# A change to a kernel

A Trainium2 kernel in Tile. Each change is traced through the code before it is run; then its result is given, and at the end why.

## The inputs

From the reference program:

~~~python
D_MODEL = 1024
BATCH = 1
SEQ = 1024
DEPTH = 2
N_MIXERS = 4
GROUP_WIDTH = D_MODEL // N_MIXERS
HEAD_DIM = 64
N_GROUP_HEADS = GROUP_WIDTH // HEAD_DIM
D_FF = 4 * D_MODEL
N_MOD = 6
RMS_EPS = 1e-6
NEG_INF = -1e30
ROPE_THETA = 500000.0
ROPE_DIM = HEAD_DIM // 4
CONV_WIDTH = 3
CMP_BLOCK = 32
CMP_STRIDE = 16
CMP_HIDDEN = 2 * HEAD_DIM
SLC_BLOCK = 64
N_SLC = 16
N_INIT_BLOCKS = 1
N_LOCAL_BLOCKS = 2
FORCE_BONUS = 1e4
WINDOW = 512
Q_BLOCK = 128
N_BRANCH = 3
GLA_DK = HEAD_DIM // 2
GLA_DV = HEAD_DIM
GLA_RANK = 16
GLA_TAU = 16.0
GLA_CHUNK = 64
GMLP_CHUNK = 128
GMLP_DIM = GROUP_WIDTH // N_GROUP_HEADS
SPLIT_SIZES = (
    GROUP_WIDTH, GROUP_WIDTH, GROUP_WIDTH,
    GROUP_WIDTH, 2 * N_BRANCH * HEAD_DIM, N_BRANCH * N_GROUP_HEADS,
    N_GROUP_HEADS * GLA_DK, N_GROUP_HEADS * GLA_DK,
    N_GROUP_HEADS * GLA_DV, N_GROUP_HEADS * GLA_DV, GLA_RANK,
    GROUP_WIDTH, GROUP_WIDTH,
)
D_IN_PROJ = sum(SPLIT_SIZES)
kernel_name = 'hybrid_parallel_group_block'
def setup_inputs(seed: int = 0) -> dict:
    key = jax.random.key(seed)
    ks = jax.random.split(key, 20)
    nrm = lambda k, shape, s: jax.random.normal(k, shape, jnp.float32) * s
    positions = (jax.random.randint(ks[2], (BATCH, 1), 0, SEQ, dtype=jnp.int32)
                 + jnp.arange(SEQ, dtype=jnp.int32)[None, :])
    return {
        'x': nrm(ks[0], (BATCH, SEQ, D_MODEL), 1.0),
        'c': nrm(ks[1], (BATCH, D_MODEL), 1.0),
        'positions': positions,
        'w_in': nrm(ks[3], (DEPTH, D_MODEL, D_IN_PROJ), D_MODEL ** -0.5),
        'conv_w': nrm(ks[4], (DEPTH, CONV_WIDTH, GROUP_WIDTH), CONV_WIDTH ** -0.5),
        'cmp_pos': nrm(ks[5], (DEPTH, 2, CMP_BLOCK, HEAD_DIM), 0.1),
        'cmp_w1': nrm(ks[6], (DEPTH, 2, CMP_BLOCK * HEAD_DIM, CMP_HIDDEN), (CMP_BLOCK * HEAD_DIM) ** -0.5),
        'cmp_w2': nrm(ks[7], (DEPTH, 2, CMP_HIDDEN, HEAD_DIM), CMP_HIDDEN ** -0.5),
        'gla_gate_w2': nrm(ks[8], (DEPTH, GLA_RANK, N_GROUP_HEADS * GLA_DK), GLA_RANK ** -0.5),
        'gla_gate_b': nrm(ks[9], (DEPTH, N_GROUP_HEADS * GLA_DK), 0.1),
        'gmlp_ws': nrm(ks[10], (DEPTH, N_GROUP_HEADS, GMLP_CHUNK, GMLP_CHUNK), 0.5 * GMLP_CHUNK ** -0.5),
        'gmlp_b': 1.0 + nrm(ks[11], (DEPTH, N_GROUP_HEADS, GMLP_CHUNK), 0.1),
        'grp_gain': 1.0 + nrm(ks[12], (DEPTH, D_MODEL), 0.1),
        'w_o': nrm(ks[13], (DEPTH, D_MODEL, D_MODEL), D_MODEL ** -0.5),
        'norm_g': 1.0 + nrm(ks[14], (DEPTH, 4, D_MODEL), 0.1),
        'w_mod': nrm(ks[15], (DEPTH, D_MODEL, N_MOD * D_MODEL), D_MODEL ** -0.5),
        'b_mod': nrm(ks[16], (DEPTH, N_MOD * D_MODEL), 0.02),
        'w_up': nrm(ks[17], (DEPTH, D_MODEL, D_FF), D_MODEL ** -0.5),
        'w_down': nrm(ks[18], (DEPTH, D_FF, D_MODEL), D_FF ** -0.5),
    }
def setup_inputs(seed=0):
    import zlib
    import numpy as np
    out = dict(_drawn_inputs(seed))
    spreads = {}
    factors = {'cmp_pos': 3.356}
    for name, (base, spread) in spreads.items():
        noise = np.random.default_rng([zlib.crc32(name.encode()), seed]).standard_normal(out[name].shape)
        drawn = base * np.exp(spread * noise) if base else spread * noise
        out[name] = __import__('jax').numpy.asarray(drawn.astype(out[name].dtype))
    for name, factor in factors.items():
        out[name] = (out[name] * factor).astype(out[name].dtype)
    return out
~~~

## The kernel

This version passes the check below. Parts that the changes do not touch are left out, as marked.

~~~python
from contextlib import ExitStack
import concourse.bass as bass
import concourse.tile as tile
from concourse import mybir
from concourse._compat import with_exitstack
F32 = mybir.dt.float32
F32R = mybir.dt.float32r
I32 = mybir.dt.int32
AF = mybir.ActivationFunctionType
ALU = mybir.AluOpType
AX = mybir.AxisListType.X
PSUM = bass.MemoryType.PSUM
DRAM = bass.MemoryType.DRAM
DEPTH = 2
T = 512
LATER = {(0, 0): 0, (0, 1): 800, (1, 0): 800, (1, 1): 800}
TT = ("mm", "mm", "t")
NEG = -1e30
EPS = 1e-6
G = 4
NGRP = 32 // G
SHUF = list(range(8, 16)) + list(range(8)) + list(range(16, 32))
TWO_PI = 6.283185307179586
MAGIC = 12582912.0
SIN_C = [1.0 / 6227020800, -1.0 / 39916800, 1.0 / 362880, -1.0 / 5040, 1.0 / 120, -1.0 / 6]
COS_C = [1.0 / 479001600, -1.0 / 3628800, 1.0 / 40320, -1.0 / 720, 1.0 / 24, -1.0 / 2]
# ... lines 27 to 30 left out
def trunk_kernel(ctx, tc, xT, c, pos, freq, sel, w_in, conv_w, cmp_pos, cmp_w1, cmp_w2,
# ... lines 32 to 35 left out
    V, A, P, PE = nc.vector, nc.scalar, nc.gpsimd, nc.tensor
    dma = nc.sync.dma_start
    def pool(name, bufs=1, **k):
        return ctx.enter_context(tc.tile_pool(name=name, bufs=bufs, **k))
    def region(name, side="left"):
        return tc.tile_pool(name=name, bufs=1, reuse_waits="tile", side=side)
    const = pool("const")
    hp = pool("h")
    work = pool("work")
    dram = pool("dram", space=DRAM)
    psum = pool("psum", space=PSUM)
    def ps(tag, shape=(128, 512)):
        return psum.tile(list(shape), F32, name="ps_" + tag, tag=tag,
                         bufs={"mm": 2, "ff": 2, "s": 2, "t": 1, "pv": 1}[tag])
    def nt():
        return work.tile([128, T], F32, name="nt", tag="nt", bufs=3)
    def otile():
        return work.tile([128, T], F32, name="of", tag="of", bufs=6)
    def htile():
        return hp.tile([128, T], F32R, name="h", tag="h", bufs=32)
    A.preload_act_table_set("natural_log_exp_and_others")
    ident = const.tile([128, 128], F32, name="ident")
    ones = const.tile([128, 128], F32, name="ones")
    bones = const.tile([128, 128], F32, name="bones")
    tri = const.tile([128, 128], F32, name="tri")
    cm = const.tile([128, 512], F32, name="cm")
    fm = const.tile([128, 128], F32, name="fm")
    cmpm = const.tile([128, 88], F32, name="cmpm")
    eps = const.tile([128, 1], F32, name="eps")
    V.memset(eps, EPS)
    V.memset(ones, 1.0)
    P.affine_select(out=ident, in_=ones, pattern=[[1, 128]], compare_op=ALU.is_equal,
                    fill=0.0, base=0, channel_multiplier=-1)
# ... lines 69 to 71 left out
    P.affine_select(out=tri, in_=bones, pattern=[[1, 128]], compare_op=ALU.is_ge,
                    fill=0.0, base=0, channel_multiplier=-1)
    V.memset(cm, 0.0)
    P.affine_select(out=fm, in_=cm[:, 0:128], pattern=[[1, 128]], compare_op=ALU.is_gt,
                    fill=NEG, base=0, channel_multiplier=-1)
    P.affine_select(out=cmpm, in_=cm[:, 0:88], pattern=[[-16, 88]], compare_op=ALU.is_ge,
                    fill=NEG, base=881, channel_multiplier=1)
    P.affine_select(out=cm[:, 384:512], in_=cm[:, 384:512], pattern=[[-1, 128]],
                    compare_op=ALU.is_ge, fill=NEG, base=0, channel_multiplier=1)
    par = []
    for l in range(DEPTH):
        d = {}
        for name, shape in (("ng", [128, 4, 8]), ("bmod", [128, 48]), ("conv", [128, 3, 2]),
                            ("gain", [128, 8]), ("mod", [128, 6, 8]),
                            ("A1", [128, 8]), ("G1", [128, 8]), ("A2", [128, 8]), ("G2", [128, 8])):
            d[name] = const.tile(shape, F32, name=f"{name}{l}")
        par.append(d)
    def load_params(l, names, load=dma):
        src = {"ng": norm_g, "bmod": b_mod, "conv": conv_w, "gain": gains}
        for n in names:
            load(out=par[l][n], in_=src[n][l])
    KS = const.tile([128, 1024], F32R, name="KS")
    KW = const.tile([128, 1024], F32R, name="KW")
    VS = const.tile([128, 8, 128], F32R, name="VS")
    VW = const.tile([128, 8, 128], F32R, name="VW")
    KC = const.tile([128, 2, 64], F32, name="KC")
    VC = const.tile([64, 128], F32R, name="VC")
    conv_halo = const.tile([128, 2, 2], F32, name="conv_halo")
    cmp_halo = const.tile([128, 2, 16], F32, name="cmp_halo")
    posb = [const.tile([128, 2, 1], F32, name=f"posb{l}") for l in range(DEPTH)]
    sel4 = const.tile([128, 32], F32, name="sel4")
    V.tensor_tensor(out=sel4, in0=ident[:, 0:32], in1=ident[:, 32:64], op=ALU.add)
    for q in (2, 3):
        V.tensor_tensor(out=sel4, in0=sel4, in1=ident[:, 32 * q:32 * q + 32], op=ALU.add)
    st_carry = const.tile([128, 64], F32, name="st_carry")
    V.memset(KC, 0.0)
    def sub(out, a, b):
        V.tensor_tensor(out=out, in0=a, in1=b, op=ALU.subtract)
    def mul(out, a, b, eng=V):
        eng.tensor_tensor(out=out, in0=a, in1=b, op=ALU.mult)
    def add(out, a, b, eng=V):
        eng.tensor_tensor(out=out, in0=a, in1=b, op=ALU.add)
    def stt(out, a, s, b, op0, op1):
        V.scalar_tensor_tensor(out=out, in0=a, scalar=s, in1=b, op0=op0, op1=op1)
    def load(tile, src):
        dma(out=tile, in_=src)
        return tile
    def logsig(out, x, tmp):
        A.activation(tmp, x, AF.Abs)
        A.activation(tmp, tmp, AF.Exp, scale=-1.0)
        A.activation(tmp, tmp, AF.Ln, bias=1.0)
        stt(out, x, 0.0, tmp, ALU.min, ALU.subtract)
    RAWB = {"a": 3, "f": 5, "b": 3}
    HLB = {"a": 4, "f": 6, "b": 4}
    lane_pool = {"a": work}
    def wraw(lane, src, shape):
        raw = lane_pool[lane].tile(shape, F32, name="raw_" + lane, tag="raw_" + lane, bufs=RAWB[lane])
        dma(out=raw, in_=src)
        return raw
    def wtile(lane, shape):
        return lane_pool[lane].tile(shape, F32R, name="w_" + lane, tag="w_" + lane, bufs=HLB[lane])
    def wunit(lane, src, shape):
        raw = wraw(lane, src, shape)
        hi = wtile(lane, shape)
        A.copy(hi, raw)
        lo = wtile(lane, shape)
        sub(lo, raw, hi.bitcast(F32))
        return hi, lo
    beside = {}
    def mm3(ps_ap, wh, wl, xh, xl, start, stop):
        PE.matmul(ps_ap, wh, xh, start=start, stop=False)
        PE.matmul(ps_ap, wh, xl, start=False, stop=False)
        PE.matmul(ps_ap, wl, xh, start=False, stop=stop)
    def gemm(ps_ap, lane, src, h, order=(0, 1, 2, 3, 4, 5, 6, 7)):
        for kh in (order[0] // 4, order[4] // 4):
            hi, lo = wunit(lane, src[:, 4 * kh:4 * kh + 4, :], [128, 4, 128])
            if lane in beside:
                next(beside[lane], None)
            for kk in order:
                if kk // 4 == kh:
                    k = kk % 4
                    mm3(ps_ap, hi[:, k, :], lo[:, k, :], h[kk][0], h[kk][1],
                        kk == order[0], kk == order[7])
    def rms_R(tiles, inv_n, pt="t", cs=slice(0, T), mk=nt):
        acc = mk()[:, cs]
        A.activation(acc, tiles[0][:, cs], AF.Square)
        for t in tiles[1:]:
            sq = mk()[:, cs]
            A.activation(sq, t[:, cs], AF.Square)
            add(acc, acc, sq)
        p = ps(pt)[:, cs]
        with tc.high_priority(offset=400):
            PE.matmul(p, ones, acc, start=True, stop=True)
            return rstd(p, inv_n, mk()[:, cs])
    def rstd(p, inv_n, R):
        A.activation(R, p, AF.Ln, bias=eps, scale=inv_n)
        A.activation(R, R, AF.Exp, scale=-0.5)
        return R
    def make_h(xt, R, Ac, shc):
        h = []
        for k in range(8):
            t = nt()
            stt(t, xt[k], Ac[:, k:k + 1], R, ALU.mult, ALU.mult)
            hi, lo = htile(), htile()
            A.activation(hi, t, AF.Identity, bias=shc[:, k:k + 1])
            stt(lo, t, shc[:, k:k + 1], hi.bitcast(F32), ALU.add, ALU.subtract)
            h.append((hi, lo))
        return h
    def group_out(y, pt, gain):
        R = rms_R(y, 1.0 / 256, pt)
        for k in range(2):
            stt(y[k], y[k], gain[:, k:k + 1], R, ALU.mult, ALU.mult)
        return y
    def split(t):
        hi, lo = htile(), htile()
        A.copy(hi, t)
        sub(lo, t, hi.bitcast(F32))
        return hi, lo
    def residual(y, Gc, R, xo, xnew, cs=slice(0, T)):
        for k in range(8):
            yk = y[k][:, cs]
            stt(yk, yk, Gc[:, k:k + 1], R, ALU.mult, ALU.mult)
            add(yk, yk, xo(k)[:, cs])
            dma(out=xnew[:, k, cs], in_=yk)
    cond = const.tile([128, 1024], F32, name="cond")
    def mod_dot(l, j, k, mk, acc):
        raw = mk(w_mod[l, 8 * j + k], [128, 1024])
        V.tensor_tensor_reduce(out=raw, in0=raw, in1=cond, scale=1.0, scalar=0.0,
                               op0=ALU.mult, op1=ALU.add, accum_out=acc)
    def mod_half(l, j, k, mk):
        mp = work.tile([128, 2], F32, name="mp", tag="mp", bufs=4)
        for kh in range(2):
            raw = mk(w_mod[l, 8 * j + k, :, kh * T:kh * T + T], [128, T])
            V.tensor_tensor_reduce(out=raw, in0=raw, in1=cond[:, kh * T:kh * T + T], scale=1.0, scalar=0.0,
                                   op0=ALU.mult, op1=ALU.add, accum_out=mp[:, kh:kh + 1])
        stt(par[l]["mod"][:, j, k:k + 1], mp[:, 0:1], mp[:, 1:2], par[l]["bmod"][:, 8 * j + k:8 * j + k + 1],
            ALU.add, ALU.add)
    def mod_scale(l, j, ks):
        d = par[l]
        m = d["mod"][:, j, ks]
        if j in (1, 4):
            stt(d["A1" if j == 1 else "A2"][:, ks], m, 1.0, d["ng"][:, 0 if j == 1 else 2, ks],
                ALU.add, ALU.mult)
        if j in (2, 5):
            mul(d["G1" if j == 2 else "G2"][:, ks], m, d["ng"][:, 1 if j == 2 else 3, ks])
    EARLY = (10, 17, 18, 19, 20, 21)
    def start():
        d = par[0]
        early = {}
        with region("kw", "right") as kw, region("rp") as rp, region("su") as su:
            def mk(src, shape):
                t = su.tile(shape, F32, name="mw", tag="mw", bufs=6)
                dma(out=t, in_=src)
                return t
            def wload(n, kh):
                raw = kw.tile([128, 4, 128], F32, name="raw_k", tag="raw_k", bufs=6)
                dma(out=raw, in_=w_in[0, n, :, 4 * kh:4 * kh + 4, :])
                return raw
            def wsplit(raw):
                hi, lo = (hp.tile([128, 4, 128], F32R, name="w_k", tag="h", bufs=32) for _ in range(2))
                A.copy(hi, raw)
                P.tensor_tensor(out=lo, in0=raw, in1=hi.bitcast(F32), op=ALU.subtract)
                return hi, lo
            def mload(k):
                return [mk(w_mod[0, 8 * j + k], [128, 1024]) for j in (0, 1)]
            halves = [slice(hf * T, hf * T + T) for hf in range(2)]
            for c_ in halves:
                dma(out=cond[:, c_], in_=c[:, c_].to_broadcast([128, T]))
            load_params(0, ("ng", "bmod"), P.dma_start)
            small = rope_loads(rp)
            mws = {0: mload(0)}
            xt = load_x(0)
            raws = [wload(n, 0) for n in EARLY]
            mws[1] = mload(1)
            for c_ in halves:
                t1, t2 = (su.tile([128, T], F32, name="ct", tag="ct", bufs=4) for _ in range(2))
                logsig(t2, cond[:, c_], t1)
                A.activation(t2, t2, AF.Exp)
                mul(cond[:, c_], cond[:, c_], t2)
            p = ps("t")
            for k in range(8):
                sq = nt()
                A.activation(sq, xt[k], AF.Square)
                PE.matmul(p, ones, sq, start=k == 0, stop=k == 7)
            R = rstd(p, 1.0 / 1024, su.tile([128, T], F32, name="R0"))
            ws = {n: wsplit(r) for n, r in zip(EARLY, raws)}
            for k in range(8):
                mul(xt[k], xt[k], R, eng=P)
            bm = d["bmod"].rearrange("p (j k) -> p j k", k=8)
            hs = []
            for k in range(8):
                ma = work.tile([128, 2, 1], F32, name="ma", tag="ma", bufs=4)
                for j, raw in enumerate(mws.pop(k)):
                    V.tensor_tensor_reduce(out=raw, in0=raw, in1=cond, scale=1.0, scalar=0.0,
                                           op0=ALU.mult, op1=ALU.add, accum_out=ma[:, j, :])
                add(d["mod"][:, 0:2, k:k + 1], ma, bm[:, 0:2, k:k + 1])
                mod_scale(0, 1, slice(k, k + 1))
                if k + 2 < 8:
                    mws[k + 2] = mload(k + 2)
                if k == 1:
                    raws = [wload(n, 1) for n in EARLY]
                t = nt()
                A.activation(t, xt[k], AF.Identity, scale=d["A1"][:, k:k + 1], bias=d["mod"][:, 0, k:k + 1])
                hs.append(split(t))
                for i, n in enumerate(EARLY):
                    if k == 0:
                        early[n] = ps(("mm", "mm", "ff", "ff", "s", "s")[i])
                    hi, lo = ws[n]
                    mm3(early[n], hi[:, k % 4, :], lo[:, k % 4, :], hs[k][0], hs[k][1], k == 0, k == 7)
                if k == 3:
                    ws = {n: wsplit(r) for n, r in zip(EARLY, raws)}
            rope_tables(rp, *small)
        load_params(0, ("conv", "gain"), P.dma_start)
        load_params(1, ("ng", "bmod", "conv", "gain"), P.dma_start)
        return hs, early
    def mods_now(l, js, lane):
        for j in js:
            for k in range(8):
                mod_half(l, j, k, lambda src, shape: wraw(lane, src, shape))
                if k == 7:
                    mod_scale(l, j, slice(0, 8))
                yield
    def mods_steps(todo, skip):
        for _ in range(skip):
            yield
        for l, j in todo:
            for k in range(8):
                mod_half(l, j, k, lambda src, shape: wraw("f", src, shape))
                if k == 7:
                    mod_scale(l, j, slice(0, 8))
                yield
    cosd = dram.tile([2, 128, T], F32, name="cosd")
    sind = dram.tile([2, 128, T], F32, name="sind")
    def rope_loads(rp):
        fr = rp.tile([128, 1, 8], F32, name="fr")
        P.dma_start(out=fr, in_=freq.unsqueeze(0).to_broadcast([128, 1, 8]))
        sl = rp.tile([17, 256], F32, name="sl")
        P.dma_start(out=sl, in_=sel)
        pi = rp.tile([128, 8, 1], I32, name="pi")
        P.dma_start(out=pi, in_=pos.unsqueeze(2))
        return fr, sl, pi
    def rope_tables(rp, fr, sl, pi):
        if True:
            def tk(n):
                return rp.tile([128, 8, 8], F32, name=n)
            pf = rp.tile([128, 8, 1], F32, name="pf")
            V.tensor_copy(pf, pi)
            a, n, x2, sn, cs = tk("a"), tk("n"), tk("x2"), tk("sn"), tk("cs")
            mul(a, pf.to_broadcast([128, 8, 8]), fr.to_broadcast([128, 8, 8]))
            V.tensor_scalar(out=n, in0=a, scalar1=1.0 / TWO_PI, scalar2=MAGIC,
                            op0=ALU.mult, op1=ALU.add)
            V.tensor_scalar(out=n, in0=n, scalar1=MAGIC, scalar2=None, op0=ALU.subtract)
            for cc in (C1, C2, C3):
                stt(a, n, -cc, a, ALU.mult, ALU.add)
            V.tensor_scalar(out=a, in0=a, scalar1=0.5, scalar2=None, op0=ALU.mult)
            mul(x2, a, a)
            for p, co in ((sn, SIN_C), (cs, COS_C)):
                V.tensor_scalar(out=p, in0=x2, scalar1=co[0], scalar2=None, op0=ALU.mult)
                for cc in co[1:]:
                    stt(p, p, cc, x2, ALU.add, ALU.mult)
            stt(sn, sn, 1.0, a, ALU.add, ALU.mult)
            V.tensor_scalar(out=cs, in0=cs, scalar1=1.0, scalar2=None, op0=ALU.add)
            sc = rp.tile([128, 8, 17], F32, name="sc")
            stt(sc[:, :, 0:8], sn, 2.0, cs, ALU.mult, ALU.mult)
            stt(n, sn, -2.0, sn, ALU.mult, ALU.mult)
            V.tensor_scalar(out=sc[:, :, 8:16], in0=n, scalar1=1.0, scalar2=None, op0=ALU.add)
            V.memset(sc[:, :, 16:17], 1.0)
            for hf in range(2):
                tp = ps("t", (17, 4, 128))
                for j in range(4):
                    PE.transpose(tp[:, j, :], sc[:, 4 * hf + j, :], ident)
                st = nt()[0:17]
                A.copy(st.rearrange("p (j t) -> p j t", j=4), tp)
                for w, dst in ((0, cosd), (128, sind)):
                    p = ps("pv")
                    PE.matmul(p, sl[:, w:w + 128], st, start=True, stop=True)
                    o = otile()
                    A.copy(o, p)
                    dma(out=dst[hf], in_=o)
    CONV0, GMLP0, GLA0, NSA0 = 0, 6, 10, 17
    def conv_part(l, hf, h, rg, lane, st_):
        d = par[l]
        y = []
        for k in range(2):
            p = ps("mm")
            gemm(p, lane, w_in[l, CONV0 + 3 * k], h)
            ah = rg.tile([128, T], F32, name="ah", tag="ah", bufs=2)
            A.copy(ah, p)
            p = ps("mm")
            gemm(p, lane, w_in[l, CONV0 + 3 * k + 1], h)
            z = rg.tile([128, T + 2], F32, name="z", tag="z", bufs=2)
            if hf == 0:
                V.memset(z[:, 0:2], 0.0)
            else:
                V.tensor_copy(z[:, 0:2], conv_halo[:, k, :])
            mul(z[:, 2:T + 2], p, ah)
            if hf == 0:
                V.tensor_copy(conv_halo[:, k, :], z[:, T:T + 2])
# ... lines 370 to 373 left out
            stt(yk, z[:, 2:T + 2], d["conv"][:, 2, k:k + 1], yk, ALU.mult, ALU.add)
            p = ps("mm")
            gemm(p, lane, w_in[l, CONV0 + 3 * k + 2], h)
            mul(yk, yk, p)
            y.append(yk)
        return group_out(y, st_[1], d["gain"][:, 0:2])
    def gmlp_part(l, hf, h, rg, lane, st_):
        d = par[l]
        wsT = rg.tile([128, 4, 128], F32, name="wsT")
        dma(out=wsT, in_=gmlp_ws[l])
        P.affine_select(out=wsT, in_=wsT, pattern=[[0, 4], [1, 128]], compare_op=ALU.is_ge,
                        fill=0.0, base=0, channel_multiplier=-1)
        bg = rg.tile([128, 2, 128], F32, name="bg")
        for g in range(4):
            r0 = 64 * (g % 2)
            dma(out=bg[r0:r0 + 64, g // 2, :], in_=gmlp_b[l, g:g + 1].to_broadcast([64, 128]))
        us = []
        xms = []
        for k in range(2):
            p = ps("mm")
            gemm(p, lane, w_in[l, GMLP0 + k], h)
            vf = rg.tile([128, T], F32, name="vf", tag="gv", bufs=3)
            A.copy(vf, p)
# ... lines 397 to 399 left out
            mean = rg.tile([128, 8, 1], F32, name="mean", bufs=2)
            V.reduce_sum(out=mean, in_=vt, axis=AX)
            V.tensor_scalar(out=mean, in0=mean, scalar1=1.0 / 64, scalar2=None, op0=ALU.mult)
            xm = rg.tile([128, 8, 64], F32, name="xm", tag="gx", bufs=2)
            sub(xm, vt, mean.to_broadcast([128, 8, 64]))
            sq = rg.tile([128, 8, 64], F32, name="sq", tag="gv", bufs=3)
            A.activation(sq, xm, AF.Square)
            var = rg.tile([128, 8, 1], F32, name="var", bufs=2)
# ... lines 408 to 421 left out
            p = ps("mm")
# ... lines 423 to 426 left out
    def gate_part(l, hf, h, gr, rg, lane, early={}):
        p = early.get(GLA0)
        if p is None:
            p = ps("mm")
            gemm(p, lane, w_in[l, GLA0], h)
        lrT = rg.tile([32, T], F32, name="lrT")
        V.memset(lrT, 1.0)
        A.copy(lrT[0:16], p[0:16])
        gates = gr.tile([128, 4, 12], F32, name="gates")
        gtmp = gr.tile([128, 4, 12], F32, name="gtmp")
# ... lines 437 to 444 left out
    def gla_part(l, hf, h, rg, lane, st_, lrT):
        d = par[l]
        def gt(shape=(128, T)):
            return rg.tile(list(shape), F32, name="g", tag="g", bufs=10)
        def inproj(k):
            p = ps("mm")
            gemm(p, lane, w_in[l, GLA0 + k], h)
            return p
        w2g = rg.tile([17, 128], F32, name="w2g")
        dma(out=w2g[0:16], in_=gla_w2[l])
        dma(out=w2g[16:17], in_=gla_b[l:l + 1])
# ... lines 456 to 465 left out
        dec = rg.tile([128, 8, 1], F32, name="dec")
# ... lines 467 to 471 left out
        A.activation(lq, p, AF.Copy, scale=32.0 ** -0.5)
# ... lines 473 to 482 left out
        A.activation(k3, k3, AF.Exp, scale=1.0 / 16)
# ... lines 484 to 486 left out
        A.activation(q2, q2, AF.Exp, scale=1.0 / 16)
# ... lines 488 to 503 left out
        for r in range(2):
            kp = ps(st_[1], (128, 4, 64))
            for j in range(4):
                for hh in range(4):
                    PE.matmul(kp[32 * hh:32 * hh + 32, j, :],
                              k3t[64 * r:64 * r + 64, j, 32 * hh:32 * hh + 32],
                              vtm[hh // 2][64 * r:64 * r + 64, j, 64 * (hh % 2):64 * (hh % 2) + 64],
                              start=True, stop=True, tile_position=(64 * r, 32 * hh))
            A.copy(kv.rearrange("p (j r) t -> p j r t", r=2)[:, :, r, :], kp)
        st = rg.tile([128, 9, 64], F32, name="st")
        if hf == 0:
            V.memset(st[:, 0, :], 0.0)
        else:
            V.tensor_copy(st[:, 0, :], st_carry)
        for n in range(8):
# ... lines 519 to 522 left out
        for k in range(2):
# ... lines 524 to 526 left out
            A.activation(gk, gk, AF.Exp)
            mul(gk, gk, p)
            sgs.append(gk)
        osb = [q1, k1]
# ... lines 531 to 535 left out
        for j in range(4):
# ... lines 537 to 541 left out
            att = ps(st_[0], (128, 4, 128))
            PE.matmul(att, k1[:, 128 * j:128 * j + 128], qx, start=True, stop=True)
            for r in range(2):
                rs = slice(64 * r, 64 * r + 64)
# ... lines 546 to 549 left out
            for k in range(2):
                for hh in (2 * k, 2 * k + 1):
                    r0 = 64 * (hh % 2)
                    PE.matmul(o[r0:r0 + 64, k, :], vtm[k][:, j, r0:r0 + 64], am[:, hh, :],
                              start=True, stop=False)
                for r in range(2):
                    PE.matmul(o[:, k, 64 * r:64 * r + 64], sb[:, r, k, :],
                              q2[:, 128 * j + 64 * r:128 * j + 64 * r + 64],
                              start=False, stop=(r == 1))
            for k in range(2):
                A.copy(osb[k][:, 128 * j:128 * j + 128], o[:, k, :])
        y = []
        for k in range(2):
            sq = otile()
            A.activation(sq, osb[k], AF.Square)
            p = ps(st_[1])
            PE.matmul(p, bones, sq, start=True, stop=True)
            A.activation(sq, p, AF.Ln, bias=eps, scale=1.0 / 64)
            A.activation(sq, sq, AF.Exp, scale=-0.5)
            mul(sq, sq, osb[k])
            mul(sq, sq, sgs[k])
            y.append(sq)
        return group_out(y, st_[1], d["gain"][:, 4:6])
    def nsa_part(l, hf, h, rg, gates, early={}):
        d = par[l]
        ns = 32 * (hf + 1)
        def pt(shape=(128, T)):
            return rg.tile(list(shape), F32, name="p", tag="P", bufs=3)
        def bt(shape=(128, T)):
            return hp.tile(list(shape), F32, name="bp", tag="h", bufs=32)
        def small(shape=(128, 4, 2)):
            return rg.tile(list(shape), F32, name="sm", tag="sm", bufs=16)
        def inproj(k):
            p = early.get(NSA0 + k)
            if p is None:
                p = ps("mm")
                gemm(p, "a", w_in[l, NSA0 + k], h)
            return p
        w2c = wraw("a", cmp_w2[l], [128, 2, 64])
        p = inproj(0)
        kvt = rg.tile([128, 2, 528], F32, name="kvt")
        if hf == 0:
            V.memset(kvt[:, :, 0:16], 0.0)
        else:
            V.tensor_copy(kvt[:, :, 0:16], cmp_halo)
        V.memset(kvt[64:128, :, 527:528], 0.0)
        for jj in range(2):
            A.copy(kvt[0:64, jj, 16:528], p[64 * jj:64 * jj + 64])
            V.tensor_copy(kvt[64:128, jj, 15:527], p[64 * jj:64 * jj + 64])
        if hf == 0:
            V.tensor_copy(cmp_halo, kvt[:, :, 512:528])
        cos, sin = (rg.tile([128, T], F32, name="cs", tag="q", bufs=4) for _ in range(2))
        dma(out=cos, in_=cosd[hf])
        dma(out=sin, in_=sind[hf])
        def rope(dst, src):
            sw, u = pt(), pt()
            V.stream_shuffle(out=sw, in_=src, mask=SHUF)
            mul(sw, sw, sin, eng=P)
            mul(u, src, cos, eng=P)
            add(dst, sw, u)
        p = inproj(1)
# ... lines 611 to 613 left out
        tk = slice(hf * T, hf * T + T)
        V.tensor_copy(KS[0:64, tk], ks[0:64])
        sub(KS[64:128, tk], ks[0:64], KS[0:64, tk].bitcast(F32))
        V.tensor_copy(KW[64:128, tk], ks[64:128])
        sub(KW[0:64, tk], ks[64:128], KW[64:128, tk].bitcast(F32))
        p = inproj(2)
        vf = pt()
        A.copy(vf, p)
        vt = ps("t", (128, 4, 128))
        for j in range(4):
            PE.transpose(vt[:, j, :], vf[:, 128 * j:128 * j + 128], ident)
        js = slice(4 * hf, 4 * hf + 4)
        for dst, c0 in ((VS, 0), (VW, 64)):
            A.copy(dst[:, js, 0:64], vt[:, :, c0:c0 + 64])
            sub(dst[:, js, 64:128], vt[:, :, c0:c0 + 64], dst[:, js, 0:64].bitcast(F32))
        qs = rg.tile([128, 2, T], F32, name="qs")
        qr = rg.tile([128, 2, T], F32, name="qr")
        for k in range(2):
            p = inproj(3 + k)
            A.activation(qs[:, k, :], p, AF.Copy, scale=0.125)
            rope(qr[:, k, :], qs[:, k, :])
        def compress():
            k5 = kvt.rearrange("p j (a s) -> p j a s", s=16)
            ws = []
            for jj in range(2):
                for q in range(4):
                    w = bt((128, 4, 128))
                    dma(out=w, in_=cmp_w1[l, jj, :, 4 * q:4 * q + 4, :])
                    ws.append(w)
            def partial(col):
                hid = ps("mm", (128, 2, 128))
                for jj in range(2):
                    for i in range(16):
                        c = i % 4
                        PE.matmul(hid[32 * c:32 * c + 32, jj, :], col(jj, i), ws[4 * jj + i // 4][:, i % 4, :],
                                  start=i < 4, stop=i >= 12, tile_position=(0, 32 * c))
                hs = pt((128, 2, 128))
                A.copy(hs, hid)
                return hs
            hx = partial(lambda jj, i: k5[:, jj, i // 8:i // 8 + 32, 2 * (i % 8)])
            hp_ = ps("mm", (128, 2, 32))
            for jj in range(2):
                PE.matmul(hp_[:, jj, :], hx[:, jj, :], sel4, start=True, stop=True)
            if hf == 0:
                pos2 = pt((128, 2, 64))
                V.memset(pos2, 0.0)
                for jj in range(2):
                    rows = slice(64 * jj, 64 * jj + 64)
                    dma(out=pos2[0:64, jj, 0:32], in_=cmp_pos[l, rows, :])
                    dma(out=pos2[64:128, jj, 0:31], in_=cmp_pos[l, rows, 1:32])
                hb = partial(lambda jj, i: pos2[:, jj, 2 * i:2 * i + 32])
                pb = ps("mm", (128, 2, 2))
                for jj in range(2):
                    PE.matmul(pb[:, jj, :], hb[:, jj, :], sel4[:, 0:2], start=True, stop=True)
                A.copy(posb[l], pb[:, :, 0:1])
            hs = pt((128, 2, 32))
            add(hs, hp_, posb[l].to_broadcast([128, 2, 32]))
            act = pt((128, 2, 32))
            logsig(act, hs, pt((128, 2, 32)))
            A.activation(act, act, AF.Exp)
            mul(hs, hs, act)
            kc = ps("mm", (128, 2, 64))
            for r in range(2):
                PE.matmul(kc[64 * r:64 * r + 64, 0, 0:32], w2c[:, 0, :], hs[:, 0, :],
                          start=True, stop=True)
            for r in range(2):
                rs = slice(64 * r, 64 * r + 64)
                A.copy(KC[rs, r, 32 * hf:32 * hf + 32], kc[rs, 0, 0:32])
            vc = ps("mm", (128, 64))
            hr = slice(32 * hf, 32 * hf + 32)
            PE.matmul(vc[hr, :], hs[:, 1, :], w2c[:, 1, :], start=True, stop=True,
                      tile_position=(0, 32 * hf))
            A.copy(VC[hr, 0:64], vc[hr, :])
            sub(VC[hr, 64:128], vc[hr, :], VC[hr, 0:64].bitcast(F32))
        compress()
        yN = qs
        for j in range(4):
            i = 4 * hf + j
            tj = slice(128 * j, 128 * j + 128)
            qh = rg.tile([128, 4, 128], F32R, name="qh", tag="q", bufs=4)
            ql = rg.tile([128, 4, 128], F32R, name="ql", tag="q", bufs=4)
            for r in range(2):
                rs = slice(64 * r, 64 * r + 64)
                hv = qh.rearrange("p (k r) t -> p k r t", r=2)[:, :, r, :]
                lv = ql.rearrange("p (k r) t -> p k r t", r=2)[:, :, r, :]
                ro = slice(64 - 64 * r, 128 - 64 * r)
                V.tensor_copy(hv[rs], qr[rs, :, tj])
                sub(lv[rs], qr[rs, :, tj], hv[rs].bitcast(F32))
                for v in (hv, lv):
                    dma(out=v[ro].bitcast(F32), in_=v[rs].bitcast(F32))
            pv = ps("pv", (128, 4, 128))
            first = [True]
            tt = [0]
            TG = ("t",) if (l, hf) == (0, 0) else TT
            def attend(cols, kn, vst, last, h0=0, nh=4):
                tt[0] += 1
                tp = ps(TG[tt[0] % len(TG)], (128, nh, 128))
                for hh in range(nh):
                    PE.transpose(tp[0:kn, hh, :], cols(h0 + hh), ident)
                th = wtile("a", [128, nh, 128])
                A.copy(th[0:kn], tp[0:kn])
                tl = wtile("a", [128, nh, 128])
                sub(tl[0:kn], tp[0:kn], th[0:kn].bitcast(F32))
                PE.matmul(pv[:, h0:h0 + nh, :], vst, th[0:kn], start=first[0], stop=False)
                PE.matmul(pv[:, h0:h0 + nh, :], vst, tl[0:kn], start=False, stop=last)
                first[0] = False
            def weights(L, gate, nm=None):
                nh = L.shape[1]
                s = small((128, nh, 2))
                if nm is not None:
                    mt = small((128, nh, 1))
                    V.tensor_tensor(out=mt, in0=nm[:, :, 0:1], in1=nm[:, :, 1:2], op=ALU.min)
                    f = small((128, nh, 2))
                    sub(f, mt.to_broadcast([128, nh, 2]), nm)
                    A.activation(f, f, AF.Exp)
                    mul(L, L, f)
                    lt = small((128, nh, 1))
                    add(lt, L[:, :, 0:1], L[:, :, 1:2])
                else:
                    lt = L[:, :, 0:1]
                rl = small((128, nh, 1))
                V.reciprocal(out=rl, in_=lt)
                if nm is not None:
                    mul(rl, rl, gate)
                    mul(s, f, rl.to_broadcast([128, nh, 2]))
                else:
                    mul(s[:, :, 0:1], rl, gate)
                return s
            def gate(bi):
                return gates[:, j, :].rearrange("p (h b) -> p h b", b=3)[:, :, bi:bi + 1]
            def branch(bi, KX, VX, pieces, far, h0, nh, last):
                two = far or len(pieces) == 2
                NM, L = small((128, nh, 2)), small((128, nh, 2))
                tiles = {}
                for pi, (k0, kn) in enumerate(pieces):
                    w = 128 * kn
                    diag = k0 + kn == i + 1
                    for hh in range(nh):
                        sp = ps("s")
                        PE.matmul(sp[:, 0:w], qh[:, h0 + hh, :], KX[:, 128 * k0:128 * k0 + w],
                                  start=True, stop=False)
                        PE.matmul(sp[:, 0:w], ql[:, h0 + hh, :], KX[:, 128 * k0:128 * k0 + w],
                                  start=False, stop=True)
                        pp = bt()
                        nmh = NM[:, hh, pi:pi + 1]
                        if diag:
# ... lines 760 to 762 left out
                            A.activation(pp[:, 0:w], pp[:, 0:w], AF.Exp, scale=-1.0, bias=nmh,
                                         accum_out=L[:, hh, pi:pi + 1])
                        else:
                            V.reduce_max(out=nmh, in_=sp[:, 0:w], axis=AX, negate=True)
                            A.activation(pp[:, 0:w], sp[:, 0:w], AF.Exp, bias=nmh,
                                         accum_out=L[:, hh, pi:pi + 1])
                        tiles[pi, hh] = pp
                if far:
                    sp = ps("s", (128, nh, 128))
                    kx = KX[:, 128 * (i - 4):128 * (i - 3)]
                    for hh in range(nh):
                        PE.matmul(sp[:, hh, :], qh[:, h0 + hh, :], kx, start=True, stop=False)
                        PE.matmul(sp[:, hh, :], ql[:, h0 + hh, :], kx, start=False, stop=True)
                    pf = bt((128, nh, 128))
                    add(pf, sp, fm.unsqueeze(1).to_broadcast([128, nh, 128]))
                    V.reduce_max(out=NM[:, :, 1:2], in_=pf, axis=AX, negate=True)
                    for hh in range(nh):
                        A.activation(pf[:, hh, :], pf[:, hh, :], AF.Exp, bias=NM[:, hh, 1:2],
                                     accum_out=L[:, hh, 1:2])
                s = weights(L, gate(bi)[:, h0:h0 + nh], NM if two else None)
                for (pi, hh), pp in tiles.items():
                    w = 128 * pieces[pi][1]
                    if hh % 2:
                        V.tensor_scalar(out=pp[:, 0:w], in0=pp[:, 0:w], scalar1=s[:, hh, pi:pi + 1],
                                        scalar2=None, op0=ALU.mult)
                    else:
                        A.activation(pp[:, 0:w], pp[:, 0:w], AF.Copy, scale=s[:, hh, pi:pi + 1])
                if far:
                    mul(pf, pf, s[:, :, 1:2].to_broadcast([128, nh, 128]))
                    attend(lambda hh: pf[:, hh - h0, :], 128, VX[:, i - 4, :], False, h0, nh)
                for pi, (k0, kn) in enumerate(pieces):
                    for kk in range(kn):
                        attend(lambda hh: tiles[pi, hh - h0][:, 128 * kk:128 * kk + 128], 128,
                               VX[:, k0 + kk, :], last and k0 + kk == i, h0, nh)
            if i < 4:
                branch(1, KS, VS, [(0, i + 1)], False, 0, 4, False)
            else:
                branch(1, KS, VS, [(0, 4), (4, i - 3)], False, 0, 4, False)
            branch(2, KW, VW, [(max(0, i - 3), min(i + 1, 4))], i >= 4, 0, 4, False)
            sp = ps("s", (128, 4, 64))
            for k in range(2):
                PE.matmul(sp[:, 2 * k:2 * k + 2, 0:ns], qs[:, k, tj], KC[:, :, 0:ns],
                          start=True, stop=True)
            pc = pt((128, 4, 64))
            add(pc[:, :, 0:ns], sp[:, :, 0:ns], cmpm[:, 56 - 8 * i:56 - 8 * i + ns].unsqueeze(1).to_broadcast([128, 4, ns]))
# ... lines 808 to 811 left out
            L = small()
# ... lines 813 to 825 left out
    xa = [dram.tile([2, 128, 8, T], F32, name=f"xa{l}") for l in range(DEPTH)]
    xb = dram.tile([2, 128, 8, T], F32, name="xb")
    h2 = {}
    def ytile():
        return work.tile([128, T], F32, name="y", tag="y", bufs=8)
    def norm(l, hf, xt):
        d = par[l]
        R = rms_R(xt, 1.0 / 1024)
        return make_h(xt, R, d["A1"], d["mod"][:, 0, :])
    def mix(l, hf, h, between=None, early={}):
# ... lines 836 to 865 left out
        with region("wo", "right" if opening else "left") as rg:
            y = []
            for o in range(8):
                p = ps("mm")
                gemm(p, "a", w_o[l, o], outs, (6, 7, 4, 5, 2, 3, 0, 1) if opening else range(8))
                yo = rg.tile([128, T], F32, name="yo", tag="yo", bufs=8)
# ... lines 872 to 875 left out
            with tc.high_priority(offset=-LATER[l, hf]):
                R = rms_R(y, 1.0 / 1024)
                residual(y, d["G1"], R,
                         lambda k: load(rg.tile([128, T], F32, name="xo", tag="xo", bufs=8 if opening else 4),
                                        (xT[hf] if l == 0 else xb[hf])[:, k, :]), xa[l][hf])
                R = rms_R(y, 1.0 / 1024)
# ... lines 882 to 885 left out
    def ff(l, hf, todo=()):
        if not todo:
            return ff_body(l, hf, None)
        steps = mods_steps(todo, 5 if hf == 0 else 20)
        y = ff_body(l, hf, lambda: next(steps, None))
        assert next(steps, 0) == 0
        return y
    def ff_body(l, hf, step):
# ... lines 894 to 896 left out
        hid = {}
        ffp = lane_pool["f"]
        def up(n):
            p = ps("ff")
            gemm(p, "f", w_up[l, n], h)
            r = ffp.tile([128, T], F32, name="r", tag="r", bufs=1)
            A.activation(r, p, AF.Relu)
            A.activation(r, r, AF.Square)
            hi = ffp.tile([128, T], F32R, name="hid", tag="hid", bufs=8)
            A.copy(hi, r)
            lo = ffp.tile([128, T], F32R, name="hid", tag="hid", bufs=8)
# ... lines 908 to 911 left out
        def wlast(n):
            raw = wraw("f", w_down[l, NGRP - 1, n], [128, G, 128])
            hi, lo = (hp.tile([128, G, 128], F32R, name="wl", tag="h", bufs=32) for _ in range(2))
            A.copy(hi, raw)
            sub(lo, raw, hi.bitcast(F32))
            return hi, lo
        def down(g, cs=slice(0, T), ws=None, yo=None):
            for n in range(8):
                hi, lo = ws[n] if ws else wunit("f", w_down[l, g, n], [128, G, 128])
# ... lines 921 to 935 left out
        def spare():
            return hp.tile([128, T], F32, name="sp", tag="h", bufs=32)
        xo = [load(spare(), xa[l][hf][:, k, :]) for k in range(8)] if last else None
        def finish(cs, R, xo, o):
            residual(y, d["G2"], R, xo, o, cs)
# ... lines 941 to 948 left out
        ws = [wlast(n) for n in range(8)] if last else None
# ... lines 950 to 956 left out
        with region("fin") as rg:
            down(NGRP - 1, yo=lambda: rg.tile([128, T], F32, name="yf", tag="yf", bufs=8))
            R = rms_R(y, 1.0 / 1024)
            finish(slice(0, T), R,
                   lambda k: load(rg.tile([128, T], F32, name="xo", tag="xo", bufs=4), xa[l][hf][:, k, :]),
                   xb[hf] if l + 1 < DEPTH else out[hf])
            return norm(l + 1, hf, y) if l + 1 < DEPTH else None
    def load_x(hf):
        xt = []
        for k in range(8):
            t = ytile()
            dma(out=t, in_=xT[hf, :, k, :])
            xt.append(t)
        return xt
    wbs = ExitStack()
    lane_pool["b"] = wbs.enter_context(region("wb", "right"))
    h, early = start()
    xt = load_x(1)
# ... lines 975 to 1006 left out
def _lay(inputs):
    import numpy as np
    g = {k: np.asarray(v) for k, v in inputs.items()}
    D = DEPTH
# ... lines 1011 to 1043 left out
def kernel(**inputs):
# ... lines 1045 to 1051 left out
    for name, a in _lay(inputs).items():
        a = _np.ascontiguousarray(a)
        arrays[f"in_{name}_dram"] = a
        args.append(nc.dram_tensor(f"in_{name}_dram", a.shape, _mybir.dt.from_np(a.dtype), kind="ExternalInput").ap())
    args.append(nc.dram_tensor("out_0_dram", (2, 128, 8, 512), F32, kind="ExternalOutput").ap())
# ... lines 1057 to 1062 left out
~~~

## The check

Each version is built for the chip and then run in the instruction-level simulator with its race detector on. The run must end, and the outputs must be finite and agree with the reference within bounds. A version can fail by a data race, a semaphore race, a deadlock, NaN or inf, wrong values, a read of memory that it has not written, or a refusal by the build. The simulator fills memory that was never written with NaN and refuses most reads of bytes that still belong to an earlier tile. Tile gives a tile its slot at its first write; tiles of one tag take their slots in the order in which the code first writes them, while other ready work may be reordered; a deadlock over slots is found when the kernel is built.

## Change 1, to the kernel above

~~~diff
--- before.py
+++ after.py
@@ -223,14 +223,18 @@
                 t = su.tile(shape, F32, name="mw", tag="mw", bufs=6)
                 dma(out=t, in_=src)
                 return t
-            def wload(n, kh):
+            def wload(n):
                 raw = kw.tile([128, 4, 128], F32, name="raw_k", tag="raw_k", bufs=6)
-                dma(out=raw, in_=w_in[0, n, :, 4 * kh:4 * kh + 4, :])
+                dma(out=raw, in_=w_in[0, n, :, 0:4, :])
+                return raw
+            def wlate(n):
+                raw = hp.tile([128, 4, 128], F32, name="w_r", tag="h", bufs=32)
+                dma(out=raw, in_=w_in[0, n, :, 4:8, :])
                 return raw
             def wsplit(raw):
                 hi, lo = (hp.tile([128, 4, 128], F32R, name="w_k", tag="h", bufs=32) for _ in range(2))
                 A.copy(hi, raw)
-                P.tensor_tensor(out=lo, in0=raw, in1=hi.bitcast(F32), op=ALU.subtract)
+                sub(lo, raw, hi.bitcast(F32))
                 return hi, lo
             def mload(k):
                 return [mk(w_mod[0, 8 * j + k], [128, 1024]) for j in (0, 1)]
@@ -241,8 +245,10 @@
             small = rope_loads(rp)
             mws = {0: mload(0)}
             xt = load_x(0)
-            raws = [wload(n, 0) for n in EARLY]
+            raws = [wload(n) for n in EARLY]
             mws[1] = mload(1)
+            mws[2] = mload(2)
+            late = [wlate(n) for n in EARLY]
             for c_ in halves:
                 t1, t2 = (su.tile([128, T], F32, name="ct", tag="ct", bufs=4) for _ in range(2))
                 logsig(t2, cond[:, c_], t1)
@@ -254,9 +260,6 @@
                 A.activation(sq, xt[k], AF.Square)
                 PE.matmul(p, ones, sq, start=k == 0, stop=k == 7)
             R = rstd(p, 1.0 / 1024, su.tile([128, T], F32, name="R0"))
-            ws = {n: wsplit(r) for n, r in zip(EARLY, raws)}
-            for k in range(8):
-                mul(xt[k], xt[k], R, eng=P)
             bm = d["bmod"].rearrange("p (j k) -> p j k", k=8)
             hs = []
             for k in range(8):
@@ -266,20 +269,22 @@
                                            op0=ALU.mult, op1=ALU.add, accum_out=ma[:, j, :])
                 add(d["mod"][:, 0:2, k:k + 1], ma, bm[:, 0:2, k:k + 1])
                 mod_scale(0, 1, slice(k, k + 1))
-                if k + 2 < 8:
-                    mws[k + 2] = mload(k + 2)
-                if k == 1:
-                    raws = [wload(n, 1) for n in EARLY]
-                t = nt()
+                if k + 3 < 8:
+                    mws[k + 3] = mload(k + 3)
+                mul(xt[k], xt[k], R)
+                t = su.tile([128, T], F32, name="ct", tag="ct", bufs=4)
                 A.activation(t, xt[k], AF.Identity, scale=d["A1"][:, k:k + 1], bias=d["mod"][:, 0, k:k + 1])
                 hs.append(split(t))
                 for i, n in enumerate(EARLY):
                     if k == 0:
                         early[n] = ps(("mm", "mm", "ff", "ff", "s", "s")[i])
-                    hi, lo = ws[n]
-                    mm3(early[n], hi[:, k % 4, :], lo[:, k % 4, :], hs[k][0], hs[k][1], k == 0, k == 7)
-                if k == 3:
-                    ws = {n: wsplit(r) for n, r in zip(EARLY, raws)}
+                    if k < 4:
+                        PE.matmul(early[n], raws[i][:, k, :], t, start=k == 0, stop=False)
+                    else:
+                        hi, lo = late[i]
+                        mm3(early[n], hi[:, k - 4, :], lo[:, k - 4, :], hs[k][0], hs[k][1], False, k == 7)
+                if k == 1:
+                    late = [wsplit(r) for r in late]
             rope_tables(rp, *small)
         load_params(0, ("conv", "gain"), P.dma_start)
         load_params(1, ("ng", "bmod", "conv", "gain"), P.dma_start)
@@ -632,6 +637,7 @@
             p = inproj(3 + k)
             A.activation(qs[:, k, :], p, AF.Copy, scale=0.125)
             rope(qr[:, k, :], qs[:, k, :])
+        CT = "pv" if (l, hf) == (0, 0) else "mm"
         def compress():
             k5 = kvt.rearrange("p j (a s) -> p j a s", s=16)
             ws = []
@@ -641,7 +647,7 @@
                     dma(out=w, in_=cmp_w1[l, jj, :, 4 * q:4 * q + 4, :])
                     ws.append(w)
             def partial(col):
-                hid = ps("mm", (128, 2, 128))
+                hid = ps(CT, (128, 2, 128))
                 for jj in range(2):
                     for i in range(16):
                         c = i % 4
@@ -650,10 +656,6 @@
                 hs = pt((128, 2, 128))
                 A.copy(hs, hid)
                 return hs
-            hx = partial(lambda jj, i: k5[:, jj, i // 8:i // 8 + 32, 2 * (i % 8)])
-            hp_ = ps("mm", (128, 2, 32))
-            for jj in range(2):
-                PE.matmul(hp_[:, jj, :], hx[:, jj, :], sel4, start=True, stop=True)
             if hf == 0:
                 pos2 = pt((128, 2, 64))
                 V.memset(pos2, 0.0)
@@ -662,24 +664,28 @@
                     dma(out=pos2[0:64, jj, 0:32], in_=cmp_pos[l, rows, :])
                     dma(out=pos2[64:128, jj, 0:31], in_=cmp_pos[l, rows, 1:32])
                 hb = partial(lambda jj, i: pos2[:, jj, 2 * i:2 * i + 32])
-                pb = ps("mm", (128, 2, 2))
+                pb = ps(CT, (128, 2, 2))
                 for jj in range(2):
                     PE.matmul(pb[:, jj, :], hb[:, jj, :], sel4[:, 0:2], start=True, stop=True)
                 A.copy(posb[l], pb[:, :, 0:1])
+            hx = partial(lambda jj, i: k5[:, jj, i // 8:i // 8 + 32, 2 * (i % 8)])
+            hp_ = ps(CT, (128, 2, 32))
+            for jj in range(2):
+                PE.matmul(hp_[:, jj, :], hx[:, jj, :], sel4, start=True, stop=True)
             hs = pt((128, 2, 32))
             add(hs, hp_, posb[l].to_broadcast([128, 2, 32]))
             act = pt((128, 2, 32))
             logsig(act, hs, pt((128, 2, 32)))
             A.activation(act, act, AF.Exp)
             mul(hs, hs, act)
-            kc = ps("mm", (128, 2, 64))
+            kc = ps(CT, (128, 2, 64))
             for r in range(2):
                 PE.matmul(kc[64 * r:64 * r + 64, 0, 0:32], w2c[:, 0, :], hs[:, 0, :],
                           start=True, stop=True)
             for r in range(2):
                 rs = slice(64 * r, 64 * r + 64)
                 A.copy(KC[rs, r, 32 * hf:32 * hf + 32], kc[rs, 0, 0:32])
-            vc = ps("mm", (128, 64))
+            vc = ps(CT, (128, 64))
             hr = slice(32 * hf, 32 * hf + 32)
             PE.matmul(vc[hr, :], hs[:, 1, :], w2c[:, 1, :], start=True, stop=True,
                       tile_position=(0, 32 * hf))
~~~

### Trace

1. Hunks in the diff's order.
- `wload` loses `kh` and loads chunks 0:4 into tag `raw_k` (6 slots). New `wlate` loads chunks 4:8 into tile `w_r`, tag `h` (32 slots, F32). `wsplit` subtracts on the Vector engine.
- Issue order: `mws[2]` and six `wlate` loads are issued before the `cond` work.
- The early `wsplit` of `raws` and the eight GpSimd multiplies are removed.
- The k loop: prefetch distance 3, `mul(xt[k], xt[k], R)` per k on Vector, `t` from tag `ct` (4 slots). Fp32 matmuls on `raws[i]` run for k < 4, `mm3` on `late[i]` for k >= 4, and `wsplit` of the late tiles at k == 1.
- `CT`: the PSUM tag in `compress` is `pv` (1 slot) for (0, 0), else `mm`.
- `compress`: the position block `pos2`/`hb`/`pb` moves ahead of `hx`/`hp_`. Tag `P` (3 slots) is taken in a new order.

2. Do the `mw` slots suffice? `mload(0)`, `mload(1)` and `mload(2)` take 2 each, six in all, equal to `bufs=6`. At k = 0, `mws.pop(0)` is reduced in place, then `mload(3)` takes those two slots. At k = 4, `mload(7)` takes the slots of `mws[4]`. At k = 5 the test `k + 3 < 8` is false. Every pop from 0 to 7 finds an entry. The reductions need only `cond`, whose loads are first on the queue. `mload(3)` is issued after all `wlate` loads, so its wait holds none of them. Closed.

3. Does tag `h` deadlock? First writes in code order: six `w_r`; hs0 and hs1 (4 tiles, 10 in all); twelve `w_k` at k = 1 (22); hs2 to hs6 (10 tiles, 32); hs7 (2 tiles, 34). Only the last two need a reused slot. The `w_r` tiles are last read by `A.copy(hi, raw)` and `sub(lo, raw, ...)` at k = 1, which wait on nothing from k = 7. Six slots are then free and two are needed. After the loop the `w_k` tiles die with the k = 7 matmuls, leaving the 16 tiles of `hs`. Every shape is 512 fp32 values per partition, so the slot size stays 2 KiB. No cycle.

4. Is `ct` overrun? `t1`, `t2`, twice, fill 4 slots, and they end at `mul(cond[:, c_], ...)`. The `t` of k = 0 to 3 reuse them; k = 4 needs t0 to be free. t0's readers are `split(t)` and the six k = 0 matmuls. Those need `raws` and the `early` tiles, all available earlier. At k = 7 a slot of some earlier `t` must be free; t3 is read by the k = 3 matmuls. No reader waits on a later `t`. The shape `[128, T]` agrees, so the space of `su` does not grow.

5. Are all bytes written before the new reads? `raws[i][:, k, :]` with k from 0 to 3 lies in the four chunks loaded by `wload`. `late[i][0][:, k - 4, :]` spans 0 to 3, chunks 4 to 7 of `w_in`. `late` is rebound to pairs at k = 1 and indexed as pairs first at k = 4. `i` enumerates the same `EARLY` for all lists. `xt[k]` is multiplied by `R` once, before the activation at the same k, and its squares were read before that. The last use of the old `ws` in `start` is gone. Closed.

6. Is the accumulation right? For each n the first matmul, at k = 0, has `start=k == 0` true. Those at k = 1 to 3 have false; `mm3` at k = 4 to 7 passes `False` for start, and the final one stops at k = 7. Six `early` tiles sit in `mm`, `mm`, `ff`, `ff`, `s`, `s`, one bank each, with no other writer between. By the PSUM page of the Trainium skill, a matmul without `first_mm` adds where the bit is set, and the first one set it over all 512 columns. The group mixes fp32 and float32r operands; both write fp32 partial sums, and each single matmul has matching operand types. The Trainium skill does not give a rule on such a mix over a group, so a small risk stays. In value, raw weight times `t` equals the former three-term product, with no dropped lo·lo term.

7. Are the operands legal? `raws[i]` is a [128,128] fp32 stationary operand, and `t` a [128,512] fp32 moving one, within the 512-column limit. `PE.matmul(p, ones, sq, ...)` has the same types. The new Vector `sub` and `mul` read two SBUF tensors starting at partition 0, so the quadrant hang of the Vector page has no instance here. The bitcast `hi` read follows its ScalarE write through a tracked tile.

8. Can one `pv` slot serve `compress` at (0, 0)? Sequence: `hid` for `hb`, read by `A.copy(hs, hid)`; `pb`, read by the copy to `posb`; `hid` for `hx`; `hp_`, read by `add(hs, hp_, ...)`; `kc`, copied to `KC`; `vc`, copied and subtracted into `VC`. Each is last read before the next is first written, and no instruction reads two of them. The attention's `pv = ps("pv", ...)` is first written in `attend`, later in the code. The rope tables' `pv` tiles end at their copies. `mix` and parts of `gla_part` are left out; `nsa_part` is a plain function, so a use of `pv` by another part comes before or after it in code order. All shapes fit one bank: the largest, (128, 2, 128), is 1 KiB.

9. Does the reorder break tag `P` with 3 slots? At hf = 0: `pos2` (1), `hb` (2), `hx` (3); then `hs` takes `pos2`'s slot, whose last readers are the `hb` matmuls. `act` takes `hb`'s, read last by `pb`; the `logsig` temporary takes `hx`'s, read last by `hp_`. Three are live together and three slots exist. At hf = 1: `hx`, `hs`, `act`, then the temporary takes `hx`'s slot, already consumed by `hp_`. `posb[l]` was written at hf = 0 and is a const tile. Closed.

10. Do the groups inside `partial` share a bank wrongly? For one `jj`, c = 0 to 3 write separate 32-partition quadrants, starting at i < 4. `jj` = 1 starts only after `jj` = 0 has stopped, so a clear of bits in the quadrant loses no open sum. The same holds for the two single-shot `hp_` and `pb` matmuls. Only the bank changed.

11. Weighing: no fault is found. The riskiest new access is the single `pv` slot across six PSUM tiles, closed by each tile's evacuation, such as `A.copy(hs, hid)`, before the next write. Next is tag `h` with 34 tiles in 32 slots, closed by the split at k = 1. The residual doubt is the mixed fp32/float32r group and the unseen lines of `mix`. The forecast is that the check is passed.

Verdict before the run: it passes the check (chance of passing: 87 in 100).

### Result

The version passed the check. It also gave the right result on a Trainium2 chip.

## Why change 1 passed

A near version deadlocked:

~~~text
DeadlockException: Deadlock detected!
Tile raw_a_2716 (needed by I-2717, InstDMACopy from kernel.py::129) is waiting for a slot of tag 'raw_a' (without tag= or offset=, a tile's tag is its name) of pool 'work' (bufs=3); all of that tag's slots are held by raw_a_2677, raw_a_2695, raw_a_609.
Tile ps_pv_722 (needed by I-723, InstMatmult from kernel.py::654) is waiting for a slot of tag 'pv' of pool 'psum' (bufs=1); all of that tag's slots are held by ps_pv_713.
Tile qh_1254 (needed by I-1256, InstTensorCopy from kernel.py::706) is waiting for a slot of tag 'q' of pool 'ns' (bufs=4); all of that tag's slots are held by qh_1074, qh_916, ql_1075, ql_917.
[cut]
~~~

From that version to this one:

~~~diff
--- before.py
+++ after.py
@@ -229,11 +229,11 @@
                 return raw
             def wlate(n):
-                lo = hp.tile([128, 4, 128], F32R, name="w_k", tag="h", bufs=32)
-                dma(out=lo.bitcast(F32), in_=w_in[0, n, :, 4:8, :])
-                return lo
-            def wsplit(lo):
-                hi = hp.tile([128, 4, 128], F32R, name="w_k", tag="h", bufs=32)
-                A.copy(hi, lo.bitcast(F32))
-                sub(lo, lo.bitcast(F32), hi.bitcast(F32))
+                raw = hp.tile([128, 4, 128], F32, name="w_r", tag="h", bufs=32)
+                dma(out=raw, in_=w_in[0, n, :, 4:8, :])
+                return raw
+            def wsplit(raw):
+                hi, lo = (hp.tile([128, 4, 128], F32R, name="w_k", tag="h", bufs=32) for _ in range(2))
+                A.copy(hi, raw)
+                sub(lo, raw, hi.bitcast(F32))
                 return hi, lo
             def mload(k):
@@ -657,8 +657,4 @@
                 A.copy(hs, hid)
                 return hs
-            hx = partial(lambda jj, i: k5[:, jj, i // 8:i // 8 + 32, 2 * (i % 8)])
-            hp_ = ps(CT, (128, 2, 32))
-            for jj in range(2):
-                PE.matmul(hp_[:, jj, :], hx[:, jj, :], sel4, start=True, stop=True)
             if hf == 0:
                 pos2 = pt((128, 2, 64))
@@ -673,4 +669,8 @@
                     PE.matmul(pb[:, jj, :], hb[:, jj, :], sel4[:, 0:2], start=True, stop=True)
                 A.copy(posb[l], pb[:, :, 0:1])
+            hx = partial(lambda jj, i: k5[:, jj, i // 8:i // 8 + 32, 2 * (i % 8)])
+            hp_ = ps(CT, (128, 2, 32))
+            for jj in range(2):
+                PE.matmul(hp_[:, jj, :], hx[:, jj, :], sel4, start=True, stop=True)
             hs = pt((128, 2, 32))
             add(hs, hp_, posb[l].to_broadcast([128, 2, 32]))
~~~

The place where it could most easily have broken is `compress` at (0, 0), where `CT` is `pv`, a tag with one PSUM slot. From the code: `add(hs, hp_, posb[l]...)` is the only read of `hp_` and also needs `posb[l]`, which at hf == 0 is copied from `pb`, itself made from `hb`.

The near version wrote `hp_` before that block. `hp_` then held the only slot, `partial` for `hb` needed it, and `hp_` could be freed only by an `add` waiting for `hb`. The message fits: ps_pv_722, needed by a matmul, waits for `pv` held by ps_pv_713. That these are the `hid` of `hb` and `hp_` is read from the code. The waits on `raw_a` and `q` are likely knock-on.

The version that passed runs the `pos2` block first, so `A.copy(posb[l], pb[:, :, 0:1])` empties the slot before `hx` and `hp_`, and `hp_` is the last tile before the `add`. The kernel before the change had the bad order but used `mm` with 2 slots: `hp_` kept one and the other served `hb` and `pb`.

The deciding rule is that a slot passes on only after its tile's last read. It comes from Tile's slot allocation and shows in the message.

The trace in hindsight. Step 8 decided it: each of the six `pv` tiles is last read before the next is written.

False steps:
- Step 2, "The reductions need only `cond`": they also read the loaded `raw`.
- Step 6, "equals the former three-term product": `mm3` leaves out lo·lo, the raw product includes it.
- Step 9, "the logsig temporary takes hx's": `logsig` writes `tmp` first and `act` last, so at both hf values `act` is the later tile; three live in three slots still holds.
- Step 10, "Only the bank changed": the `hb` group also moved ahead of `hx`.

Step 8 rested partly on the left-out `mix`. The pass, on simulator and chip, settles the doubt over the fp32/float32r group here.

To carry over. When a change moves a chain of PSUM tiles to a tag with one slot, check for each tile that its last read needs nothing produced through a later tile of that tag.
